# Four-bank PSUM ring, with four weight slabs open, for the output projections of the two attention mixers

A Trainium2 kernel in raw Bass, reviewed for correctness before it was run.

## The reference

~~~python
import jax, jax.numpy as jnp
from jax import lax
import numpy as np
D_MODEL = 1024
BATCH = 1
SEQ = 512
DEPTH = 2
N_MIXERS = 4
HEAD_DIM = 64
N_HEADS = D_MODEL // HEAD_DIM
SWA_KV_HEADS = 4
SWA_WINDOW = 128
SWA_BLOCK = 128
NSA_KV_GROUPS = 2
NSA_CMP_LEN = 32
NSA_CMP_STRIDE = 16
NSA_SEL_LEN = 64
NSA_TOPK = 8
NSA_WINDOW = 512
NSA_QBLOCK = 64
NSA_FORCE_BONUS = 1.0e4
GLA_HEADS = 4
GLA_DK = D_MODEL // 2
GLA_DV = D_MODEL
GLA_GATE_RANK = 16
GLA_TAU = 16.0
GLA_CHUNK = 64
POOL_WINDOWS = (2, 4, 8, 16)
POOL_GROUP = D_MODEL // 4
MEM_LEN = 256
XATTN_HEADS = 4
FFN_DIM = 2816
DN_ALPHA = (2 * DEPTH) ** 0.25
DN_BETA = (8 * DEPTH) ** -0.25
LN_EPS = 1e-5
NEG_INF = -1e30
SWA_IN = N_HEADS * HEAD_DIM + 2 * SWA_KV_HEADS * HEAD_DIM
NSA_IN = N_HEADS * HEAD_DIM + 6 * NSA_KV_GROUPS * HEAD_DIM + 3 * N_HEADS
GLA_IN = 2 * GLA_DK + 2 * GLA_DV + GLA_GATE_RANK
kernel_name = 'hybrid_interleaved_deepnorm_macaron_block'
def layer_norm(x, g, b):
    xf = x.astype(jnp.float32)
    mu = jnp.mean(xf, -1, keepdims=True)
    var = jnp.mean(jnp.square(xf - mu), -1, keepdims=True)
    return ((xf - mu) * lax.rsqrt(var + LN_EPS) * g + b).astype(x.dtype)
def alibi_slopes(n):
    return jnp.exp2(-8.0 * jnp.arange(1, n + 1, dtype=jnp.float32) / n)
def swiglu(x, w_gate, w_up, w_down):
    return (jax.nn.silu(x @ w_gate) * (x @ w_up)) @ w_down
def swa_mixer(x, w_in, sinks, w_out):
    B, S, _ = x.shape
    H, G, d, L = N_HEADS, SWA_KV_HEADS, HEAD_DIM, SWA_BLOCK
    R = H // G
    nb = S // L
    q, k, v = jnp.split(x @ w_in, [H * d, H * d + G * d], axis=-1)
    q = q.reshape(B, nb, L, G, R, d) * d ** -0.5
    k = k.reshape(B, nb, L, G, d)
    v = v.reshape(B, nb, L, G, d)
    prev = lambda t: jnp.concatenate([jnp.zeros_like(t[:, :1]), t[:, :-1]], axis=1)
    kb = jnp.concatenate([prev(k), k], axis=2)
    vb = jnp.concatenate([prev(v), v], axis=2)
    q_abs = jnp.arange(nb)[:, None] * L + jnp.arange(L)[None, :]
    k_abs = jnp.arange(nb)[:, None] * L - L + jnp.arange(2 * L)[None, :]
    dist = q_abs[:, :, None] - k_abs[:, None, :]
    valid = (dist >= 0) & (dist < SWA_WINDOW) & (k_abs[:, None, :] >= 0)
    slopes = alibi_slopes(H).reshape(1, G, R, 1, 1)
    s = jnp.einsum('bnqgrd,bnkgd->bngrqk', q, kb).astype(jnp.float32)
    s = s - slopes * dist[:, None, None].astype(jnp.float32)
    s = jnp.where(valid[:, None, None], s, NEG_INF)
    sink = sinks.astype(jnp.float32).reshape(1, 1, G, R, 1, 1)
    m = jnp.maximum(jnp.max(s, -1, keepdims=True), sink)
    e = jnp.exp(s - m)
    p = e / (jnp.sum(e, -1, keepdims=True) + jnp.exp(sink - m))
    o = jnp.einsum('bngrqk,bnkgd->bnqgrd', p.astype(v.dtype), vb)
    return o.reshape(B, S, H * d) @ w_out
def nsa_mixer(x, w_in, cmp_pos, cmp_w1, cmp_w2, w_out):
    B, S, _ = x.shape
    H, G, d = N_HEADS, NSA_KV_GROUPS, HEAD_DIM
    R = H // G
    L, STR, SL, W, QB = NSA_CMP_LEN, NSA_CMP_STRIDE, NSA_SEL_LEN, NSA_WINDOW, NSA_QBLOCK
    n_cmp = S // STR - 1
    n_sel = S // SL
    topk = min(NSA_TOPK, n_sel)
    f32 = jnp.float32
    splits = [H * d + i * G * d for i in range(7)]
    q, kc, vc, ks, vs, kw, vw, gl = jnp.split(x @ w_in, splits, axis=-1)
    q = q.reshape(B, S, G, R, d) * d ** -0.5
    kv = lambda t: t.reshape(B, S, G, d)
    slopes = alibi_slopes(H).reshape(G, R)
    t_pos = jnp.arange(S)
    def compress(t, pos, w1, w2):
        c = t.reshape(B, S // STR, STR, G, d)
        blocks = jnp.concatenate([c[:, :-1], c[:, 1:]], axis=2) + pos[:, None, :]
        return jax.nn.gelu(jnp.einsum('bnlgd,lde->bnge', blocks, w1)) @ w2
    k_cmp = compress(kv(kc), cmp_pos[0], cmp_w1[0], cmp_w2[0])
    v_cmp = compress(kv(vc), cmp_pos[1], cmp_w1[1], cmp_w2[1])
    blk = jnp.arange(n_cmp) * STR
    dist_c = (t_pos[:, None] - (blk[None, :] + (L - 1) / 2)).astype(f32)
    valid_c = (blk[None, :] + L - 1) <= t_pos[:, None]
    s_c = jnp.einsum('bsgrd,bngd->bgrsn', q, k_cmp).astype(f32) - slopes[:, :, None, None] * dist_c
    p_c = jnp.where(valid_c, jax.nn.softmax(jnp.where(valid_c, s_c, NEG_INF), axis=-1), 0.0)
    o_cmp = jnp.einsum('bgrsn,bngd->bsgrd', p_c.astype(x.dtype), v_cmp)
    sel_start = jnp.arange(n_sel) * SL
    overlap = ((blk[:, None] < sel_start[None, :] + SL) & (blk[:, None] + L > sel_start[None, :])).astype(f32)
    imp = jnp.einsum('bgrsn,nm->bgsm', p_c, overlap)
    cur = t_pos // SL
    j = jnp.arange(n_sel)
    causal_sel = j[None, :] <= cur[:, None]
    forced = (j[None, :] == 0) | (j[None, :] == cur[:, None]) | (j[None, :] == cur[:, None] - 1)
    score = jnp.where(causal_sel, imp + jnp.where(forced, NSA_FORCE_BONUS, 0.0), NEG_INF)
    top_score, sel_idx = lax.top_k(score, topk)
    sel_ok = top_score > 0.5 * NEG_INF
    ks_blocks = kv(ks).reshape(B, n_sel, SL, G, d).transpose(0, 3, 1, 2, 4)
    vs_blocks = kv(vs).reshape(B, n_sel, SL, G, d).transpose(0, 3, 1, 2, 4)
    kw_pad = jnp.pad(kv(kw), ((0, 0), (W, 0), (0, 0), (0, 0)))
    vw_pad = jnp.pad(kv(vw), ((0, 0), (W, 0), (0, 0), (0, 0)))
    b_ix = jnp.arange(B)[:, None, None, None]
    g_ix = jnp.arange(G)[None, :, None, None]
    def query_block(c):
        q0 = c * QB
        qc = lax.dynamic_slice_in_dim(q, q0, QB, axis=1)
        tq = q0 + jnp.arange(QB)
        idx = lax.dynamic_slice_in_dim(sel_idx, q0, QB, axis=2)
        ok = lax.dynamic_slice_in_dim(sel_ok, q0, QB, axis=2)
        k_sel = ks_blocks[b_ix, g_ix, idx]
        v_sel = vs_blocks[b_ix, g_ix, idx]
        kpos = idx[..., None] * SL + jnp.arange(SL)
        dsel = tq[None, None, :, None, None] - kpos
        msel = ok[..., None] & (dsel >= 0)
        s = jnp.einsum('bqgrd,bgqkld->bgrqkl', qc, k_sel).astype(f32)
        s = s - slopes[None, :, :, None, None, None] * dsel[:, :, None].astype(f32)
        s = jnp.where(msel[:, :, None], s, NEG_INF).reshape(B, G, R, QB, topk * SL)
        p = jax.nn.softmax(s, axis=-1).reshape(B, G, R, QB, topk, SL).astype(x.dtype)
        o_sel = jnp.einsum('bgrqkl,bgqkld->bqgrd', p, v_sel)
        kwin = lax.dynamic_slice_in_dim(kw_pad, q0, W + QB, axis=1)
        vwin = lax.dynamic_slice_in_dim(vw_pad, q0, W + QB, axis=1)
        wpos = q0 - W + jnp.arange(W + QB)
        dw = tq[:, None] - wpos[None, :]
        mw = (dw >= 0) & (dw < W) & (wpos[None, :] >= 0)
        sw = jnp.einsum('bqgrd,bkgd->bgrqk', qc, kwin).astype(f32) - slopes[:, :, None, None] * dw.astype(f32)
        pw = jax.nn.softmax(jnp.where(mw, sw, NEG_INF), axis=-1).astype(x.dtype)
        o_win = jnp.einsum('bgrqk,bkgd->bqgrd', pw, vwin)
        return o_sel, o_win
    o_sel, o_win = lax.map(query_block, jnp.arange(S // QB))
    o_sel = jnp.moveaxis(o_sel, 0, 1).reshape(B, S, G, R, d)
    o_win = jnp.moveaxis(o_win, 0, 1).reshape(B, S, G, R, d)
    g = jax.nn.sigmoid(gl.astype(f32)).reshape(B, S, 3, G, R)[..., None]
    o = g[:, :, 0] * o_cmp + g[:, :, 1] * o_sel + g[:, :, 2] * o_win
    return o.astype(x.dtype).reshape(B, S, H * d) @ w_out
def gla_mixer(x, w_in, w_gate2, b_gate, norm_g, w_out):
    B, S, _ = x.shape
    H, C = GLA_HEADS, GLA_CHUNK
    dk, dv = GLA_DK // H, GLA_DV // H
    nc = S // C
    f32 = jnp.float32
    q, k, v, g_lr, r = jnp.split(
        x @ w_in, [GLA_DK, 2 * GLA_DK, 2 * GLA_DK + GLA_DV, 2 * GLA_DK + GLA_DV + GLA_GATE_RANK], axis=-1)
    log_a = jax.nn.log_sigmoid((g_lr @ w_gate2 + b_gate).astype(f32)) / GLA_TAU
    def chunks(t, hd):
        return t.astype(f32).reshape(B, nc, C, H, hd).transpose(1, 0, 3, 2, 4)
    qc = chunks(q, dk) * dk ** -0.5
    kc = chunks(k, dk)
    vc = chunks(v, dv)
    bc = jnp.cumsum(chunks(log_a, dk), axis=3)
    causal = jnp.tril(jnp.ones((C, C), dtype=bool))
    def step(state, inp):
        q_, k_, v_, b_ = inp
        decay = jnp.exp(jnp.where(causal[:, :, None], b_[:, :, :, None, :] - b_[:, :, None, :, :], NEG_INF))
        att = jnp.einsum('bhik,bhjk,bhijk->bhij', q_, k_, decay)
        out = jnp.einsum('bhij,bhjv->bhiv', att, v_) + jnp.einsum('bhik,bhkv->bhiv', q_ * jnp.exp(b_), state)
        b_last = b_[:, :, -1, :]
        state = jnp.exp(b_last)[..., None] * state + jnp.einsum(
            'bhjk,bhjv->bhkv', k_ * jnp.exp(b_last[:, :, None, :] - b_), v_)
        return state, out
    state0 = jnp.zeros((B, H, dk, dv), f32)
    _, o = lax.scan(step, state0, (qc, kc, vc, bc))
    o = o.transpose(1, 0, 3, 2, 4).reshape(B, S, H, dv)
    o = o * lax.rsqrt(jnp.mean(jnp.square(o), -1, keepdims=True) + LN_EPS) * norm_g
    o = o.reshape(B, S, GLA_DV) * jax.nn.silu(r.astype(f32))
    return o.astype(x.dtype) @ w_out
def pool_mixer(x, w_grp, scale):
    B, S, D = x.shape
    ng = len(POOL_WINDOWS)
    xg = x.astype(jnp.float32).reshape(B, S, ng, POOL_GROUP)
    csum = jnp.pad(jnp.cumsum(xg, axis=1), ((0, 0), (1, 0), (0, 0), (0, 0)))
    t = jnp.arange(S)
    pooled = []
    for gi, w in enumerate(POOL_WINDOWS):
        lo = jnp.maximum(t + 1 - w, 0)
        cg = csum[:, :, gi]
        total = cg[:, 1:] - cg[:, lo]
        pooled.append(total / (t + 1 - lo).astype(jnp.float32)[:, None])
    pooled = jnp.stack(pooled, axis=2)
    y = jnp.einsum('bsgc,gce->bsge', pooled - xg, w_grp.astype(jnp.float32)).reshape(B, S, D) * scale
    return y.astype(x.dtype)
def mem_cross_attention(x, mem, w_q, w_kv, w_o):
    B, S, D = x.shape
    M = mem.shape[1]
    Hx = XATTN_HEADS
    dh = D // Hx
    q = (x @ w_q).reshape(B, S, Hx, dh) * dh ** -0.5
    k, v = jnp.split(mem @ w_kv, 2, axis=-1)
    k = k.reshape(B, M, Hx, dh)
    v = v.reshape(B, M, Hx, dh)
    s = jnp.einsum('bshd,bmhd->bhsm', q, k).astype(jnp.float32)
    p = jax.nn.softmax(s, axis=-1).astype(v.dtype)
    o = jnp.einsum('bhsm,bmhd->bshd', p, v).reshape(B, S, D)
    return o @ w_o
def setup_inputs(seed: int = 0) -> dict:
    key = jax.random.key(seed)
    keys = jax.random.split(key, 28)
    D, F, d, H = D_MODEL, FFN_DIM, HEAD_DIM, N_HEADS
    nA, nB, nC, nD = [len(range(k, DEPTH, N_MIXERS)) for k in range(N_MIXERS)]
    L = NSA_CMP_LEN
    def nrm(i, shape, scale):
        return scale * jax.random.normal(keys[i], shape, jnp.float32)
    return {
        'x': nrm(0, (BATCH, SEQ, D), 1.0),
        'mem': nrm(1, (BATCH, MEM_LEN, D), 1.0),
        'ln_g': jnp.ones((DEPTH, 4, D), jnp.float32) + nrm(2, (DEPTH, 4, D), 0.02),
        'ln_b': nrm(3, (DEPTH, 4, D), 0.02),
        'ffn1_w_gate': nrm(4, (DEPTH, D, F), D ** -0.5),
        'ffn1_w_up': nrm(5, (DEPTH, D, F), D ** -0.5),
        'ffn1_w_down': nrm(6, (DEPTH, F, D), DN_BETA * F ** -0.5),
        'ffn2_w_gate': nrm(7, (DEPTH, D, F), D ** -0.5),
        'ffn2_w_up': nrm(8, (DEPTH, D, F), D ** -0.5),
        'ffn2_w_down': nrm(9, (DEPTH, F, D), DN_BETA * F ** -0.5),
        'xattn_w_q': nrm(10, (DEPTH, D, D), D ** -0.5),
        'xattn_w_kv': nrm(11, (DEPTH, D, 2 * D), D ** -0.5),
        'xattn_w_o': nrm(12, (DEPTH, D, D), DN_BETA * D ** -0.5),
        'swa_w_in': nrm(13, (nA, D, SWA_IN), D ** -0.5),
        'swa_sinks': nrm(14, (nA, H), 1.0),
        'swa_w_out': nrm(15, (nA, H * d, D), DN_BETA * D ** -0.5),
        'nsa_w_in': nrm(16, (nB, D, NSA_IN), D ** -0.5),
        'nsa_cmp_pos': nrm(17, (nB, 2, L, d), 0.1),
        'nsa_cmp_w1': nrm(18, (nB, 2, L, d, d), (L * d) ** -0.5),
        'nsa_cmp_w2': nrm(19, (nB, 2, d, d), d ** -0.5),
        'nsa_w_out': nrm(20, (nB, H * d, D), DN_BETA * D ** -0.5),
        'gla_w_in': nrm(21, (nC, D, GLA_IN), D ** -0.5),
        'gla_w_gate2': nrm(22, (nC, GLA_GATE_RANK, GLA_DK), GLA_GATE_RANK ** -0.5),
        'gla_b_gate': nrm(23, (nC, GLA_DK), 0.1),
        'gla_norm_g': jnp.ones((nC, GLA_DV // GLA_HEADS), jnp.float32) + nrm(24, (nC, GLA_DV // GLA_HEADS), 0.02),
        'gla_w_out': nrm(25, (nC, GLA_DV, D), DN_BETA * GLA_DV ** -0.5),
        'pool_w': nrm(26, (nD, len(POOL_WINDOWS), POOL_GROUP, POOL_GROUP), DN_BETA * POOL_GROUP ** -0.5),
        'pool_scale': jnp.ones((nD, D), jnp.float32) + nrm(27, (nD, D), 0.02),
    }
def reference(x, mem, ln_g, ln_b,
              ffn1_w_gate, ffn1_w_up, ffn1_w_down, ffn2_w_gate, ffn2_w_up, ffn2_w_down,
              xattn_w_q, xattn_w_kv, xattn_w_o,
              swa_w_in, swa_sinks, swa_w_out,
              nsa_w_in, nsa_cmp_pos, nsa_cmp_w1, nsa_cmp_w2, nsa_w_out,
              gla_w_in, gla_w_gate2, gla_b_gate, gla_norm_g, gla_w_out,
              pool_w, pool_scale):
    for i in range(DEPTH):
        kind = i % N_MIXERS
        j = i // N_MIXERS
        x = layer_norm(DN_ALPHA * x + 0.5 * swiglu(x, ffn1_w_gate[i], ffn1_w_up[i], ffn1_w_down[i]),
                       ln_g[i, 0], ln_b[i, 0])
        if kind == 0:
            y = swa_mixer(x, swa_w_in[j], swa_sinks[j], swa_w_out[j])
        elif kind == 1:
            y = nsa_mixer(x, nsa_w_in[j], nsa_cmp_pos[j], nsa_cmp_w1[j], nsa_cmp_w2[j], nsa_w_out[j])
        elif kind == 2:
            y = gla_mixer(x, gla_w_in[j], gla_w_gate2[j], gla_b_gate[j], gla_norm_g[j], gla_w_out[j])
        else:
            y = pool_mixer(x, pool_w[j], pool_scale[j])
        x = layer_norm(DN_ALPHA * x + y, ln_g[i, 1], ln_b[i, 1])
        x = layer_norm(DN_ALPHA * x + mem_cross_attention(x, mem, xattn_w_q[i], xattn_w_kv[i], xattn_w_o[i]),
                       ln_g[i, 2], ln_b[i, 2])
        x = layer_norm(DN_ALPHA * x + 0.5 * swiglu(x, ffn2_w_gate[i], ffn2_w_up[i], ffn2_w_down[i]),
                       ln_g[i, 3], ln_b[i, 3])
    return x
_drawn_inputs = setup_inputs
def setup_inputs(seed=0):
    import zlib
    import numpy as np
    out = dict(_drawn_inputs(seed))
    spreads = {}
    factors = {'swa_sinks': 2.918, 'nsa_cmp_pos': 5.17}
    for name, (base, spread) in spreads.items():
        noise = np.random.default_rng([zlib.crc32(name.encode()), seed]).standard_normal(out[name].shape)
        drawn = base * np.exp(spread * noise) if base else spread * noise
        out[name] = __import__('jax').numpy.asarray(drawn.astype(out[name].dtype))
    for name, factor in factors.items():
        out[name] = (out[name] * factor).astype(out[name].dtype)
    return out
~~~

## The kernel before

This version passed the check below.

Parts that the change does not touch are left out, as marked.

~~~python
from contextlib import ExitStack
import numpy as np
import concourse.bass as bass
from concourse import mybir
ALU = mybir.AluOpType
ACT = mybir.ActivationFunctionType
AX = mybir.AxisListType
F32 = mybir.dt.float32
F32R = mybir.dt.float32r
I32 = mybir.dt.int32
P = 128
D = 1024
KC = D // P
SEQ = 512
NT = SEQ // P
MEM = 256
DEPTH = 2
HEADS = 16
FFN = 2816
FPARTS = (8, 7, 7)
NPAIR = sum(FPARTS)
NCMP = SEQ // 16 - 1
EPS = 1e-5
ALPHA = (2 * DEPTH) ** 0.25
MASKED = -1.0e34
EMPTY = -1.0e29
SLOTS = 4
RAW = 3
SLAB = KC * P
NLN = 4 * DEPTH
KEEPS = (2, 3, 6)
X_PARTS = (0, 1, 2, 4, 6, 8)
LAST = (3, 4, 5, 6, 7)
FILL = {0: ((0, 0, 1), (0, 1, 1), (0, 2, 2), (0, 4, 2), (0, 6, 1)),
        1: ((0, 7, 1), (0, 8, 2), (0, 10, 2), (0, 12, 2), (0, 14, 2)),
        2: ((1, 0, 1), (1, 1, 1), (1, 2, 1)),
        3: ((1, 3, 1), (1, 4, 1)),
        4: ((1, 5, 1), (1, 6, 1)),
        5: ((1, 8, 2), (1, 10, 2), (1, 12, 2), (1, 14, 2), (1, 7, 1))}
FILL_BEHIND = {1: (1, 3), 5: (1, 4)}
X_BANK = (6, 4)
FILL_BANK = (5, 7)
TOKENS = {"swa": {0: 1, 1: 2, 2: 3}, "nsa": {1: 2, 3: 3}}
OUT_BANK = (7, 6, 5)
UP_BANK = (2, 3, 4, 5)
FIRST_BANK = (2, 3, 4)
S_BANK = (4, 5, 6)
T_BANK = {"swa": (2, 3), "nsa": (2, 3, 1), "x": (2, 3)}
O_BANK = {"swa": (0, 1), "nsa": (0,), "x": (0, 1)}
Q_BANK = 7
B_MEAN, B_RSTD, B_SHIFT, B_VAR = 0, 1, 2, 3
def head_pairs(kind):
    if kind == "swa":
        return [(i, i + 4) if e == 0 else (8 + i, 12 + i) for i in range(4) for e in range(2)]
    return [(c, c + 8) for c in range(8)]
def slope(head):
    return float(2.0 ** (-8.0 * (head + 1) / HEADS))
class Stage:
    def __init__(self, kind, layer, ln):
        self.kind, self.layer, self.ln = kind, layer, ln
        self.up, self.out, self.fill = [], [], []
        self.slab, self.fill0, self.sem = {}, 0, {}
        self.within = [(0, k) for k in range(KC - 2)]
        self.early = [(1, k) for k in range(KC - 2)] + [(j, KC - 2) for j in range(2)] + [(2, k) for k in range(KC - 1)]
        self.keeps = ln in KEEPS
    def x_at(self, t, bank, j):
        return bank[X_BANK[j % 2]][:] if len(self.fill) == 5 else t[:, j, :]
class Unit:
    def __init__(self, n, p, half, br, g, idx, i, width):
        self.n, self.p, self.half, self.br, self.g, self.idx, self.i, self.width = n, p, half, br, g, idx, i, width
class Turn:
    def __init__(self, m, p, br, g, parts, at, need):
        self.m, self.p, self.br, self.g, self.parts, self.at, self.need = m, p, br, g, parts, at, need
class Mixer:
    BEHIND = 2
    def __init__(self, kind):
        self.kind, self.pairs = kind, head_pairs(kind)
        lag = 6 if kind == "swa" else 7
        self.units, self.turns, self.values, self.base = [], [], [], []
        g = 0
        for p in range(8):
            self.base.append(len(self.units))
            first = len(self.values)
            for br in (("swa",) if kind == "swa" else ("sel", "cmp", "win")):
                n0 = len(self.units)
                if br == "cmp":
                    self.units.append(Unit(n0, p, None, br, None, 0, None, 256))
                    self.turn(p, br, None, [(None, 0)], n0 + lag + 3, n0)
# ... lines 89 to 103 left out
                g += 1
            self.values[first:] = sorted(self.values[first:], key=lambda v: v[-1].at)
        self.base.append(len(self.units))
        self.turns.sort(key=lambda t: (t.at, t.m))
# ... lines 108 to 119 left out
    def on_act(self, m):
        return self.kind == "nsa" and m % 2 == 0
    def copies(self, m):
        return sum(self.on_act(k) == self.on_act(m) for k in range(m + 1))
# ... lines 124 to 129 left out
    def reciprocals(self, u):
        return sum(v.br == "cmp" or v.idx % 2 for v in self.units[:u.n + 1]) + (u.br != "cmp" and u.idx % 2 == 0)
    def queries(self, j):
        return list(range(j, min(j + 2, NT))) if self.kind == "swa" else list(range(j, NT))
# ... lines 134 to 146 left out
    def q_rounded(self, n):
        at = {"swa": (5, 3), "nsa": (13, 12)}[self.kind]
        return [p + 1 for p in range(7) if n == self.base[p] + at[p > 0]]
    def q_rest(self, n):
        at = {"swa": (6, 4), "nsa": (15, 14)}[self.kind]
        return [p + 1 for p in range(7) if n == self.base[p] + at[p > 0]]
def kv_order(kind):
    return ["ks0", "ks1", "q0", "v0", "v1"] if kind == "swa" else ["kc", "vc", "ks", "kw", "q0", "vs", "vw", "gl"]
def plan():
# ... lines 156 to 160 left out
    for ln in range(NLN):
        layer, which = divmod(ln, 4)
        kind = ("ffn", ("swa", "nsa")[layer % 2], "x", "ffn")[which]
        st = Stage(kind, layer, ln)
        st.fill0 = fills
        if kind == "ffn":
            for nf in FPARTS:
                st.up.append([(slab(), slab()) for _ in range(nf)])
                st.out.append([slab(nf) for _ in range(KC)])
        elif kind == "x":
            st.slab = {f"q{c}": slab() for c in range(KC)}
            st.out.append([slab() for _ in range(KC)])
# ... lines 173 to 181 left out
def build(nc, io):
# ... lines 183 to 185 left out
    with ExitStack() as ctx:
        def sb(name, shape, dt=F32):
            return ctx.enter_context(nc.sbuf_tensor(name, shape, dt))
        def sem(name):
            return ctx.enter_context(nc.semaphore(name))
# ... lines 191 to 200 left out
        with nc.sbuf_tensor("ra", [P, 4096], F32R) as ra:
            pass
        rf = sb("rf", [P, 4096])
        with nc.sbuf_tensor("pt", [P, 4, SEQ], F32R) as pt:
# ... lines 205 to 253 left out
        bank = [ctx.enter_context(nc.psum_tensor(f"bank{i}", [P, 512], F32)) for i in range(8)]
# ... lines 255 to 297 left out
        for st in stages:
# ... lines 299 to 302 left out
            else:
                names = ("khi", "klo", "vhi", "vlo", "qhi", "qlo", "s", "add", "p", "rinv", "pn", "t", "ta", "td",
                         "pv", "ohi", "olo", "chain")
                if st.kind == "nsa":
                    names += ("stk", "stk2", "c1", "bsb", "hsum", "gelu", "c2", "chi", "clo", "gexp", "gate",
                              "zero", "post", "gated")
            st.sem = {k: sem(f"{k}_{st.ln}") for k in names}
        mixers = {k: Mixer(k) for k in ("swa", "nsa")}
        final = stages[-1]
        block = ctx.enter_context(nc.Block())
# ... lines 313 to 322 left out
        def based(st, j):
            return KC * len([n for n in range(1, st.ln) if n - 1 not in KEEPS]) + j + 1
        def out_reads(st, part, j):
            before = sum(KC * (len(s.out) - 1) + 1 for s in stages[:st.ln])
            return before + KC * part + j + 1
# ... lines 328 to 355 left out
        def _(pool):
# ... lines 357 to 389 left out
                                   base=-1, pattern=[[1, 256]], channel_multiplier=-1).then_inc(dist_ready, 1)
                pool.memset(cd[:, :, NCMP:NCMP + 1], EMPTY).then_inc(dist_ready, 1)
                pool.wait_ge(consts_in, 64)
                pool.tensor_scalar(nsinks[:], sinks[:], -1.0, None, ALU.mult).then_inc(sinks_neg, 1)
            def base(st, j):
                pool.tensor_tensor(t[:, j, :], x_hi[:, j, :].bitcast(F32), x_lo[:, j, :].bitcast(F32),
                                   ALU.add).then_inc(base_in, 1)
            def ffn(st):
                for part in range(len(FPARTS)):
                    for n, (gate, up) in enumerate(st.up[part]):
                        feed(up + 2)
                        if st.ln == 0 and part == 0 and n == 4:
                            masks()
                        if st.ln == 0 and part == 1 and n == 1:
                            memory_split(1)
                        if part == 0 and st.ln - 1 not in KEEPS and st.ln and n >= 2 and n < 6:
                            if n == 2:
                                pool.wait_ge(x_ready, KC * (st.ln + 1))
                            base(st, 2 * (n - 2))
                            base(st, 2 * (n - 2) + 1)
                    for s in st.out[part]:
                        feed(s + 3)
            def out_bases(st, scratch, count, load=None):
                first = st.out[0][0]
                feed(first + 2)
                pool.wait_ge(scratch, count)
                for j in range(KC):
                    base(st, j)
                    if j == 2 or j >= 4:
                        feed(first + max(j, 3))
                if load:
                    memory_split(load)
                feed(st.out[0][-1] + 3)
            def memory_split(n):
                pool.wait_ge(mem_hi_ready, n)
                pool.tensor_tensor(mem_lo, mem_raw, mem_hi.bitcast(F32), ALU.subtract).then_inc(mem_lo_ready, 1)
            def mixer(st):
                z, M = st.sem, mixers[st.kind]
                order = kv_order(st.kind)
                if st.kind == "nsa":
                    pool.wait_ge(slab_done, st.slab[order[0]])
                    pool.memset(kcmp.bitcast(F32), 0.0).then_inc(z["zero"], 1)
                    for n in range(2):
                        pool.memset(hsum[n], 0.0).then_inc(z["zero"], 1)
                    pool.wait_ge(x_ready, KC * (st.ln + 1))
                    pool.memset(vcmp, 0.0).then_inc(z["zero"], 1)
                    pool.wait_ge(cmp_in, 32)
                    for n in range(2):
                        pool.tensor_copy(stack[n][:, 1024:1056], cpos[:, 32 * n:32 * n + 32]).then_inc(z["stk"], 1)
                feed(st.slab["q1"] + (1 if st.kind == "swa" else 0))
                for n in range(M.n + 1):
                    if st.kind == "nsa" and n in (7, 9):
                        feed(st.slab["q2" if n == 7 else "q3"])
                    for p, k in M.q_chunks(n):
# ... lines 444 to 480 left out
            def norm(st):
                first = (st.fill[-1][2] if st.fill else st.out[-1])[-1] + 1
                for j in range(KC):
                    if j == 0:
                        feed(first + (2 if len(st.fill) < 3 else 1))
                    elif j == 1:
                        feed(first + 2)
                    elif j == 6:
                        feed(first + 3)
                    pool.wait_ge(x_full, kept(stages[st.ln + 1], j))
                    pool.tensor_tensor(x_lo[:, j, :], t[:, j, :], x_hi[:, j, :].bitcast(F32),
                                       ALU.subtract).then_inc(x_ready, 1)
            for st in stages:
                if st.kind == "ffn":
                    ffn(st)
                elif st.kind == "x":
                    cross(st)
                else:
# ... lines 499 to 508 left out
        def _(act):
# ... lines 510 to 534 left out
            def memory_round(n):
                act.wait_ge(mem_in, 16 * n)
                act.activation(mem_hi, mem_raw, ACT.Copy).then_inc(mem_hi_ready, 1)
            def ffn(st):
                z = st.sem
                def gate(part, n, pair):
# ... lines 541 to 547 left out
                def hi(n, pair):
                    act.wait_ge(z["hidden"], pair + 1)
                    act.activation(h_hi[:, n, :], hidden[pair % 2], ACT.Copy).then_inc(z["hhi"], 1)
                pair = 0
                for part, nf in enumerate(FPARTS):
# ... lines 553 to 566 left out
            def square_chunk(st, j):
                n0 = KC * st.ln
                if j == 2:
                    act.activation(scratch1, eps[:, 0:1], ACT.Sqrt).then_inc(root_ready, 1)
                act.wait_ge(dev, n0 + j + 1)
                if j >= 2:
                    act.wait_ge(qsum_ready, 7 * st.ln + max(j - 2, 1))
# ... lines 574 to 637 left out
            def q_round(st, M, p, b):
                z = st.sem
                for half in range(2):
                    r = slice(64 * half, 64 * half + 64)
                    dst = (h_hi, h_lo)[half]
                    act.activation(dst[r, 6 + p % 2, :], b[r, :], ACT.Copy,
                                   scale=0.125 / slope(M.pairs[p][half])).then_inc(z["qhi"], 1)
# ... lines 645 to 648 left out
            def mixer(st):
# ... lines 650 to 680 left out
                    for n in range(2):
                        act.wait_ge(z["hsum"], n + 1)
                        act.activation(ch1[n][0:64, :], hsum[n][0:64, :], ACT.Gelu_apprx_tanh).then_inc(z["gelu"], 1)
                    act.wait_ge(z["c2"], 1)
                    act.wait_ge(z["zero"], 4)
                    act.activation(kcmp[:, 0, :, 0:NCMP],
                                   bank[4][:, 0:64].rearrange("p (g n) -> p g n", g=2)[:, :, 0:NCMP],
                                   ACT.Copy).then_inc(z["chi"], 1)
                    act.wait_ge(z["c2"], 2)
                    for b in range(2):
                        for g in range(2):
                            r = slice(32 * g, 32 * g + 32)
                            act.activation(vcmp[64 * b + 32 * g:64 * b + 32 * g + 32, P * b + 64 * g:P * b + 64 * g + 64],
                                           bank[6][r, 0:64], ACT.Copy).then_inc(z["chi"], 1)
                    values_nsa(st, 0)
                    feed(sl["q1"])
                    values_nsa(st, 1)
                act.wait_ge(dist_ready, 5)
                for n in range(M.end):
                    for p, k in M.q_chunks(n):
                        if k == 4:
                            feed(sl[f"q{p}"] + 3 if p < 7 else st.out[0][0] + 2)
                    if n < M.n:
                        exponentials(st, M, M.units[n])
                    if st.kind == "nsa" and n in TOKENS["nsa"]:
                        values_nsa(st, TOKENS["nsa"][n])
                    if st.kind == "swa" and n == max(TOKENS["swa"]):
                        act.wait_ge(slab_done, sl["v1"] + 1)
                        act.activation(vals[:, :, 0:2, :].rearrange("p b i d -> p i b d"),
                                       bank[0][:].rearrange("p (i b d) -> p i b d", i=2, b=2), ACT.Copy).then_inc(z["vhi"], 1)
                    if st.kind == "nsa" and n in (5, 7):
                        feed(sl["q2" if n == 5 else "q3"])
                    turned(st, M, n)
                    for p in M.q_rounded(n):
                        act.wait_ge(slab_done, sl[f"q{p}"] + 1)
                        q_round(st, M, p, bank[Q_BANK])
                    for p in range(8):
                        v = M.last_value(p)
                        if M.after[v] + 1 == n:
                            act.wait_ge(z["pv"], v + 1)
                            act.activation(h_hi[:, p, :], bank[M.o_bank(p)][:], ACT.Copy).then_inc(z["ohi"], 1)
                memory_in()
                out_squares(st, 2 if st.kind == "swa" else 3)
            def values_nsa(st, k):
                z = st.sem
                i = NT - 1 - k
                src = bank[(7, 0, 1, 2)[k]]
                if k < NT - 1:
                    act.wait_ge(z["post"], k + 1)
# ... lines 730 to 753 left out
            def cross(st):
                z, sl = st.sem, st.slab
                def q_copy(c):
# ... lines 757 to 759 left out
                    act.wait_ge(slab_done, sl[f"q{c}"] + 1)
                    act.activation(h_hi[:, 4 + 2 * (h % 2) + f, :], b[:], ACT.Copy, scale=1 / 16).then_inc(z["qhi"], 1)
                def turned(h, j):
                    act.wait_ge(z["t"], 2 * h + j + 1)
# ... lines 764 to 768 left out
                for h in range(4):
# ... lines 770 to 783 left out
                    if h < 2:
                        q_copy(2 * h + 5)
                    elif h == 2:
                        feed(st.out[0][0] + 3)
                    for f in range(2):
                        act.wait_ge(z["pv"], 2 * h + f + 1)
                        act.activation(h_hi[:, 2 * h + f, :], bank[O_BANK["x"][f]][:], ACT.Copy).then_inc(z["ohi"], 1)
                out_squares(st)
            for st in stages:
                if st.kind == "ffn":
                    ffn(st)
                elif st.kind == "x":
                    cross(st)
                else:
                    mixer(st)
                norm(st)
                if st.ln == 1:
                    act.dma_start(cpos[:], io["cmp_pos"]).then_inc(cmp_in, 16)
                    act.wait_ge(mem_lo_ready, 2)
                    act.dma_start(f2[:, 2048:4096], io["cmp_w1"]).then_inc(cmp_in, 16)
        @block.vector
        def _(dve):
            dve.wait_ge(iota_done, 3)
            dve.tensor_copy(dist[:, 0:512], dist_i[:, 0:512]).then_inc(dist_f, 1)
            dve.tensor_scalar(dist[:, 512:640], dist_i[:, 512:640], 15.5, None, ALU.add).then_inc(dist_f, 1)
            dve.tensor_copy(dist[:, 640:896], dist_i[:, 640:896]).then_inc(dist_f, 1)
            def remainder(s):
                dve.wait_ge(hi_ready, s + 1)
                dve.tensor_tensor(w_lo[:, slot(s), :], w_raw[:, s % RAW, :], w_hi[:, slot(s), :].bitcast(F32),
                                  ALU.subtract).then_inc(lo_dve, 1)
            for k in range(KC):
                dve.wait_ge(xhi_ready, k + 1)
                dve.tensor_tensor(x_lo[:, k, :], t[:, k, :], x_hi[:, k, :].bitcast(F32),
                                  ALU.subtract).then_inc(x_ready, 1)
                if k == 0:
                    remainder(0)
            def out_chunk(st, part, j):
                b = bank[OUT_BANK[j % 3]]
                n0 = KC * st.ln
                parts = len(st.out)
                last = part == parts - 1
                tj = t[:, j, :]
                if part == 0 and st.ln - 1 in KEEPS:
                    dve.wait_ge(x_full, kept(st, j))
                elif part == 0 and st.ln:
                    dve.wait_ge(base_in, based(st, j))
                if not last:
                    dve.wait_ge(slab_done, st.out[part][j] + 1)
                    if part == 0:
                        dve.scalar_tensor_tensor(out=tj, in0=tj, scalar=ALPHA, in1=b[:], op0=ALU.mult,
                                                 op1=ALU.add).then_inc(out_free, 1)
                    else:
                        dve.wait_ge(out_free, out_reads(st, part - 1, j))
                        dve.tensor_tensor(tj, tj, b[:], ALU.add).then_inc(out_free, 1)
                    return
                if part:
                    dve.wait_ge(out_free, out_reads(st, part - 1, j))
                if j == 0:
                    dve.wait_ge(slab_done, st.out[part][0] + 1)
                    if part == 0:
                        dve.scalar_tensor_tensor(out=tj, in0=tj, scalar=ALPHA, in1=b[:], op0=ALU.mult,
                                                 op1=ALU.add).then_inc(out_free, 1)
                    else:
                        dve.tensor_tensor(tj, tj, b[:], ALU.add).then_inc(out_free, 1)
                    dve.wait_ge(shift_ready, st.ln + 1)
                    dve.tensor_tensor(tj, tj, bank[B_SHIFT][:], ALU.subtract).then_inc(dev, 1)
                    return
                if part == 0:
# ... lines 852 to 858 left out
                dve.wait_ge(upre, 7 * st.ln + j)
                dve.tensor_tensor(tj, tj, b[:], ALU.add).then_inc(dev, 1)
                dve.wait_ge(dev, n0 + j + 1)
                sofar = bank[B_MEAN][:]
                if j == 1:
# ... lines 864 to 879 left out
            def norm(st):
# ... lines 881 to 939 left out
                fill(len(st.fill))
            def ffn(st):
                z = st.sem
                def hid(part, n, pair):
# ... lines 944 to 981 left out
            def mixer(st):
# ... lines 983 to 1040 left out
                def biased(u):
# ... lines 1042 to 1057 left out
                    if u.n >= ring:
                        dve.wait_ge(z["p"], u.n - ring + 1)
                    w = u.width
                    h = M.pairs[u.p][u.half]
# ... lines 1062 to 1074 left out
                for n in range(M.end):
# ... lines 1076 to 1094 left out
                    for p in range(8):
                        if M.after[M.last_value(p)] + 1 == n:
                            dve.wait_ge(z["ohi"], p + 1)
                            dve.tensor_tensor(h_lo[:, p, :], bank[M.o_bank(p)][:],
                                              h_hi[:, p, :].bitcast(F32), ALU.subtract).then_inc(z["olo"], 1)
                for j in range(KC):
                    out_chunk(st, 0, j)
            def cross(st):
# ... lines 1103 to 1112 left out
                for h in range(4):
# ... lines 1114 to 1129 left out
                    for f in range(2):
                        dve.wait_ge(z["ohi"], 2 * h + f + 1)
                        dve.tensor_tensor(h_lo[:, 2 * h + f, :], bank[O_BANK["x"][f]][:],
                                          h_hi[:, 2 * h + f, :].bitcast(F32), ALU.subtract).then_inc(z["olo"], 1)
                for j in range(KC):
                    out_chunk(st, 0, j)
            for st in stages:
                if st.kind == "ffn":
                    ffn(st)
                elif st.kind == "x":
                    cross(st)
                else:
# ... lines 1142 to 1144 left out
        def _(pe):
            def chunk(s, dst, m_hi, m_lo, k, n, moving=SEQ):
                w = slice(k * P, (k + 1) * P)
                if k == 0:
# ... lines 1149 to 1154 left out
            def product(s, dst, m_hi, m_lo, n):
                for k in range(n):
                    chunk(s, dst, m_hi, m_lo, k, n)
            def together(st, group):
                behind = 2
# ... lines 1160 to 1214 left out
                pe.wait_ge(hi_ready, s + 1)
                for k in range(KC):
                    pe.matmul(dst, w_hi[:, slot(s), k * P:(k + 1) * P], x_hi[:, k, :], start=k == 0, stop=False)
                for k in range(KC):
                    pe.matmul(dst, w_hi[:, slot(s), k * P:(k + 1) * P], x_lo[:, k, :], start=False, stop=False)
                wait_lo(pe, s)
                for k in range(KC):
                    last = pe.matmul(dst, w_lo[:, slot(s), k * P:(k + 1) * P], x_hi[:, k, :], start=False,
                                     stop=k == KC - 1)
                last.then_inc(slab_done, 1)
            def token_major(ss, b, i, src_hi, src_lo, width):
                a = slot(ss[0])
                assert a + len(ss) <= SLOTS
                rows = slice(i * P, (i + 1) * P)
                for k in range(KC):
                    w = slice(k * P, (k + 1) * P)
                    hi, lo = w_hi[:, a:a + len(ss), w], w_lo[:, a:a + len(ss), w]
                    dst = b.rearrange("p (s d) -> p s d", d=P)
                    pe.matmul(dst, src_hi[:, k, rows], hi, start=k == 0, stop=False)
                    pe.matmul(dst, src_lo[:, k, rows], hi, start=False, stop=False)
                    last = pe.matmul(dst, src_hi[:, k, rows], lo, start=False, stop=k == KC - 1)
                return last
            def out_slab(st, part, j, chunks):
                z = st.sem
                last = part == len(st.out) - 1
                s, n = st.out[part][j], (FPARTS[part] if st.kind == "ffn" else KC)
                h0 = sum(FPARTS[:part])
                for k in chunks:
                    if k == 0 and j >= 3:
                        if not last:
                            pe.wait_ge(out_free, out_reads(st, part, j - 3))
                        elif j == 3:
                            pe.wait_ge(out_free, out_reads(st, part, 0))
                        else:
                            pe.wait_ge(dev, KC * st.ln + j - 2)
                    if k == 0 and j < 3 and part:
                        pe.wait_ge(out_free, out_reads(st, part - 1, (6, 7, 5)[j]))
                    if j == 0 or (st.kind != "ffn" and j < 3):
                        pe.wait_ge(z["hlo"] if st.kind == "ffn" else z["olo"], h0 + k + 1)
                    chunk(s, bank[OUT_BANK[j % 3]][:], h_hi, h_lo, k, n)
            def fill_slabs(st, m, chunks=range(KC)):
                lay, c, ss = st.fill[m]
                b = bank[FILL_BANK[m % 2]]
                if m >= 2:
                    pe.wait_ge(fill_lo, st.fill0 + m - 1)
                elif m == 0:
                    pe.wait_ge(mem_lo_ready, 1 if st.ln == 0 else 3 if st.ln == 5 else 2)
                    pe.wait_ge(dev, KC * st.ln + 6)
                elif chunks[0] == 0:
                    pe.wait_ge(dev, KC * st.ln + 7)
                if c < KC:
                    for n, s in enumerate(ss):
                        for k in chunks:
                            chunk(s, b[:, MEM * n:MEM * (n + 1)], mem_hi, mem_lo, k, KC)
                    return
                for s in ss:
                    wait_lo(pe, s)
                for i in range(2):
                    if 4 * i in chunks:
                        last = token_major(ss, b[:, 256 * i:256 * i + 256], i, mem_hi, mem_lo, 256)
                if KC - 1 in chunks:
                    last.then_inc(slab_done, 2)
            def warm(n):
                for _ in range(n):
                    pe.matmul(bank[4][:, 0:P], ones[:], ones[:], start=True, stop=True)
            def norm(st):
# ... lines 1281 to 1283 left out
                if st is final:
                    total = dtotal
                    pe.wait_ge(dsum_ready, 7 * st.ln + 6)
                    pe.matmul(bank[B_MEAN][:], ones[:], dsum, start=True, stop=False)
                    pe.wait_ge(dev, KC * (st.ln + 1))
                    pe.matmul(bank[B_MEAN][:], ones[:], t[:, KC - 1, :], start=False, stop=True).then_inc(mean_rep, 1)
                elif not st.fill:
                    warm(6)
                pe.wait_ge(dsum_ready, 7 * st.ln + 7)
# ... lines 1293 to 1315 left out
            def shift(st):
                pe.wait_ge(pool_set, 6)
                pe.wait_ge(out_free, out_reads(st, len(st.out) - 1, 0))
                pe.matmul(bank[B_SHIFT][:], ones8[:], t[:, 0, :], start=True, stop=True).then_inc(shift_ready, 1)
            def out(st, part, begun):
                n = FPARTS[part] if st.kind == "ffn" else KC
                for j in range(KC):
                    out_slab(st, part, j, range(begun.get(j, 0), n))
                    if j == 1 and part == len(st.out) - 1:
                        shift(st)
            def ffn(st):
                z = st.sem
                pair = 0
                for part, nf in enumerate(FPARTS):
                    for n in range(nf):
# ... lines 1331 to 1339 left out
                        else:
# ... lines 1341 to 1346 left out
                            if part and n < 2 and (2 * pair + 1) % 4 == 3:
                                pe.wait_ge(out_free, out_reads(st, part - 1, 5))
                            product(up, bank[UP_BANK[(2 * pair + 1) % 4]][:], x_hi, x_lo, KC)
                        pair += 1
# ... lines 1351 to 1356 left out
            def q_chunk(st, M, p, k):
                if k == 0:
                    pe.wait_ge(st.sem["qlo"], 2 * p)
                    if p == 1 and st.kind == "nsa":
                        pe.wait_ge(st.sem["gexp"], 1)
                chunk(st.slab[f"q{p}"], bank[Q_BANK][:], x_hi, x_lo, k, KC)
# ... lines 1363 to 1410 left out
            def values(st, M, v):
# ... lines 1412 to 1423 left out
                begin, end = v == M.first_value(p), v == M.last_value(p)
                ring = len(O_BANK[st.kind])
                if begin and p >= ring:
                    pe.wait_ge(z["olo"], p - ring + 1)
                elif begin and p == 0 and st.kind == "swa":
                    pe.wait_ge(z["vhi"], 1)
                    pe.wait_ge(z["vlo"], 1)
                elif begin and p == 0:
                    pe.wait_ge(z["vhi"], NT)
                    pe.wait_ge(z["chi"], 5)
# ... lines 1434 to 1447 left out
            def mixer(st):
# ... lines 1449 to 1484 left out
                for n in range(M.end):
                    if n < M.n:
                        scores(st, M, M.units[n])
                    if n in TOKENS[st.kind]:
                        tokens(st, TOKENS[st.kind][n])
                    for p, k in M.q_chunks(n):
                        q_chunk(st, M, p, k)
                    if n in M.within:
                        if n == M.within[0]:
                            pe.wait_ge(z["qlo"], 16)
                        for j, k in st.within[:1]:
                            out_slab(st, 0, j, range(k, k + 1))
                        st.within = st.within[1:]
                    for tn in M.turns:
                        if tn.at == n:
                            turn(st, M, tn)
                    if n == M.n:
                        pe.wait_ge(z["add"], M.n)
                    if n >= M.n:
                        early(st, 1)
                    for v in range(len(M.values)):
                        if M.after[v] == n:
                            values(st, M, v)
                    if n >= M.n:
                        early(st, 1)
                early(st, 15)
                out(st, 0, {0: 7, 1: 7, 2: 7})
            def tokens(st, k):
                sl = st.slab
                if st.kind == "swa":
                    last = token_major([sl["v0"], sl["v1"]], bank[k // 2][:, 256 * (k % 2):256 * (k % 2) + 256], k, x_hi, x_lo,
                                       256)
                    if k == NT - 1:
                        last.then_inc(slab_done, 2)
                    return
                last = token_major([sl["vs"], sl["vw"], sl["gl"]], bank[(7, 0, 1, 2)[k]][:, 0:384], NT - 1 - k, x_hi, x_lo,
                                   384)
                if k == NT - 1:
                    last.then_inc(slab_done, 3)
                else:
                    last.then_inc(st.sem["post"], 1)
            def early(st, count):
                for j, k in st.early[:count]:
                    out_slab(st, 0, j, range(k, k + 1))
                st.early = st.early[count:]
            def cross(st):
                z, sl = st.sem, st.slab
                alone(st, sl["q0"], bank[2][:])
                product(sl["q1"], bank[3][:], x_hi, x_lo, KC)
                product(sl["q2"], bank[4][:], x_hi, x_lo, KC)
                fill_banks(st)
# ... lines 1536 to 1539 left out
                def scores_x(h, v):
                    b = bank[(5, 4)[v % 2]]
                    if h:
                        pe.wait_ge(z["p"], 2 * v - 2)
                    elif v == 1:
                        pe.wait_ge(z["qlo"], 3)
                    for i in range(2):
                        r = slice(P * (2 * (v % 2) + i), P * (2 * (v % 2) + i) + P)
                        o = b[:, MEM * i:MEM * i + MEM]
                        for f in range(2):
                            at = 4 + 2 * (h % 2) + f
                            c = 2 * h + f
                            pe.matmul(o, h_hi[:, at, r], memk[:, 0, c, :], start=f == 0, stop=False)
                            pe.matmul(o, h_lo[:, at, r], memk[:, 0, c, :], start=False, stop=False)
                            last = pe.matmul(o, h_hi[:, at, r], memk[:, 1, c, :], start=False, stop=f == 1)
                    last.then_inc(z["s"], 1)
                def turn_x(h, j):
# ... lines 1557 to 1577 left out
                for h in range(4):
# ... lines 1579 to 1581 left out
                    if h < 2:
                        q(2 * h + 4)
                    elif h == 2:
                        pe.wait_ge(z["qlo"], 7)
                        out_slab(st, 0, 0, range(0, 4))
# ... lines 1587 to 1595 left out
                    if h < 2:
                        q(2 * h + 5)
                    elif h == 2:
                        out_slab(st, 0, 1, range(2, 4))
                    else:
# ... lines 1601 to 1604 left out
            for st in stages:
                if st.kind == "ffn":
                    ffn(st)
                elif st.kind == "x":
                    cross(st)
                else:
# ... lines 1611 to 1615 left out
def lay_out(a):
    w8, w7 = [], []
    mem_slabs = [slabs(w) for w in a["xattn_w_kv"]]
    def ffn(i, gate, up, down):
        g, u = slabs(a[gate][i]), slabs(a[up][i])
        at = 0
# ... lines 1622 to 1674 left out
def kernel(**inputs):
# ... lines 1676 to 1679 left out
    io = {k: nc.dram_tensor(k + "_dram", v.shape, mybir.dt.from_np(v.dtype), kind="ExternalInput").ap()
          for k, v in arrays.items()}
    io["out"] = nc.dram_tensor("out_dram", (P, KC, SEQ), F32, kind="ExternalOutput").ap()
# ... lines 1683 to 1686 left out
~~~

## The change

The output projection of the swa and nsa stages now rotates through four PSUM banks, 7, 6, 5 and 4, instead of three. Bank 4 is free once the last scores have been biased. A fourth output slab can therefore run chunks 0 to 6 on the tensor engine while the last head pairs are still being finished. The weight feeds on ScalarE and GpSimd are moved up so that the fourth slab is present in time, and the ring waits in `out_slab` follow the ring length. The ffn and cross-attention stages keep three banks.

~~~diff
--- before.py
+++ after.py
@@ -40,9 +40,9 @@
 FILL_BEHIND = {1: (1, 3), 5: (1, 4)}
 X_BANK = (6, 4)
 FILL_BANK = (5, 7)
 TOKENS = {"swa": {0: 1, 1: 2, 2: 3}, "nsa": {1: 2, 3: 3}}
-OUT_BANK = (7, 6, 5)
+OUT_BANK = {"ffn": (7, 6, 5), "x": (7, 6, 5), "swa": (7, 6, 5, 4), "nsa": (7, 6, 5, 4)}
 UP_BANK = (2, 3, 4, 5)
 FIRST_BANK = (2, 3, 4)
 S_BANK = (4, 5, 6)
 T_BANK = {"swa": (2, 3), "nsa": (2, 3, 1), "x": (2, 3)}
@@ -60,9 +60,10 @@
         self.kind, self.layer, self.ln = kind, layer, ln
         self.up, self.out, self.fill = [], [], []
         self.slab, self.fill0, self.sem = {}, 0, {}
         self.within = [(0, k) for k in range(KC - 2)]
-        self.early = [(1, k) for k in range(KC - 2)] + [(j, KC - 2) for j in range(2)] + [(2, k) for k in range(KC - 1)]
+        self.early = [(1, k) for k in range(KC - 2)] + [(j, KC - 2) for j in range(2)]
+        self.early += [(j, k) for j in (2, 3) for k in range(KC - 1)]
         self.keeps = ln in KEEPS
     def x_at(self, t, bank, j):
         return bank[X_BANK[j % 2]][:] if len(self.fill) == 5 else t[:, j, :]
 class Unit:
@@ -410,9 +411,9 @@
                     for s in st.out[part]:
                         feed(s + 3)
             def out_bases(st, scratch, count, load=None):
                 first = st.out[0][0]
-                feed(first + 2)
+                feed(first + (2 if st.kind == "x" else 3))
                 pool.wait_ge(scratch, count)
                 for j in range(KC):
                     base(st, j)
                     if j == 2 or j >= 4:
@@ -701,8 +702,10 @@
                         if k == 4:
                             feed(sl[f"q{p}"] + 3 if p < 7 else st.out[0][0] + 2)
                     if n < M.n:
                         exponentials(st, M, M.units[n])
+                    if n == M.n:
+                        feed(st.out[0][3])
                     if st.kind == "nsa" and n in TOKENS["nsa"]:
                         values_nsa(st, TOKENS["nsa"][n])
                     if st.kind == "swa" and n == max(TOKENS["swa"]):
                         act.wait_ge(slab_done, sl["v1"] + 1)
@@ -817,9 +820,9 @@
                                   ALU.subtract).then_inc(x_ready, 1)
                 if k == 0:
                     remainder(0)
             def out_chunk(st, part, j):
-                b = bank[OUT_BANK[j % 3]]
+                b = bank[OUT_BANK[st.kind][j % len(OUT_BANK[st.kind])]]
                 n0 = KC * st.ln
                 parts = len(st.out)
                 last = part == parts - 1
                 tj = t[:, j, :]
@@ -1235,24 +1238,25 @@
                     last = pe.matmul(dst, src_hi[:, k, rows], lo, start=False, stop=k == KC - 1)
                 return last
             def out_slab(st, part, j, chunks):
                 z = st.sem
+                ring = len(OUT_BANK[st.kind])
                 last = part == len(st.out) - 1
                 s, n = st.out[part][j], (FPARTS[part] if st.kind == "ffn" else KC)
                 h0 = sum(FPARTS[:part])
                 for k in chunks:
-                    if k == 0 and j >= 3:
+                    if k == 0 and j >= ring:
                         if not last:
-                            pe.wait_ge(out_free, out_reads(st, part, j - 3))
-                        elif j == 3:
+                            pe.wait_ge(out_free, out_reads(st, part, j - ring))
+                        elif j == ring:
                             pe.wait_ge(out_free, out_reads(st, part, 0))
                         else:
-                            pe.wait_ge(dev, KC * st.ln + j - 2)
+                            pe.wait_ge(dev, KC * st.ln + j - ring + 1)
                     if k == 0 and j < 3 and part:
                         pe.wait_ge(out_free, out_reads(st, part - 1, (6, 7, 5)[j]))
-                    if j == 0 or (st.kind != "ffn" and j < 3):
+                    if j == 0 or (st.kind != "ffn" and j < ring):
                         pe.wait_ge(z["hlo"] if st.kind == "ffn" else z["olo"], h0 + k + 1)
-                    chunk(s, bank[OUT_BANK[j % 3]][:], h_hi, h_lo, k, n)
+                    chunk(s, bank[OUT_BANK[st.kind][j % ring]][:], h_hi, h_lo, k, n)
             def fill_slabs(st, m, chunks=range(KC)):
                 lay, c, ss = st.fill[m]
                 b = bank[FILL_BANK[m % 2]]
                 if m >= 2:
@@ -1506,10 +1510,10 @@
                         if M.after[v] == n:
                             values(st, M, v)
                     if n >= M.n:
                         early(st, 1)
-                early(st, 15)
-                out(st, 0, {0: 7, 1: 7, 2: 7})
+                early(st, 22)
+                out(st, 0, {0: 7, 1: 7, 2: 7, 3: 7})
             def tokens(st, k):
                 sl = st.slab
                 if st.kind == "swa":
                     last = token_major([sl["v0"], sl["v1"]], bank[k // 2][:, 256 * (k % 2):256 * (k % 2) + 256], k, x_hi, x_lo,
~~~

## The check

The check is the build for the chip, then a run in the instruction-level simulator with its race detector on. The run must end, and the outputs must be finite and agree with the reference within bounds. The ways it can end:

A. it passes
B. a data race: two accesses to the same memory (SBUF, PSUM or DRAM) that nothing orders, a PSUM bank conflict among them
C. a semaphore race: a wait that different increments can meet, or an increment or clear that is not ordered with a wait and can change what the wait sees
D. deadlock or hang: instructions wait on each other for ever, whether the build finds the cycle, the simulator stops, or the run times out
E. NaN or inf turns up in an output or on the way
F. wrong values: finite, but they differ from the reference by more than the check allows
G. a read of memory that was never written or still holds another tile's data, or an access out of bounds
H. the build refuses the kernel: no space, an operand or instruction that the hardware rules do not allow, or a check of the builder such as low-precision accumulation
I. the chip stops the program with an error

## The review, before the run

The new mapping for swa and nsa is j = 0..7 → banks 7, 6, 5, 4, 7, 6, 5, 4. It was 7, 6, 5, 7, 6, 5, 7, 6.

**Reuse inside the ring: safe.**
- j=4 (bank 7) waits for `out_reads(st, part, 0)`, which is chunk 0's read.
- j=5, 6 and 7 wait for `dev` ≥ n0+2, n0+3 and n0+4 through `KC * st.ln + j - ring + 1`. Those counts cover the reads of chunks 1, 2 and 3, the earlier owners of banks 6, 5 and 4.
- For ring 3 the formula reduces to the old `j - 2`.

**Bank 4 against scores: safe.** `S_BANK` includes 4. The first chunk of slab 3 comes from `early`, after `pe.wait_ge(z["add"], M.n)`. That wait already protected banks 5 and 6.

**Inputs of slab 3: safe.** `j < ring` keeps the `olo` wait for slab 3. The early list has 6+2+7+7 = 22 entries, drained by `early(st, 22)`. `out` then starts slabs 0 to 3 at chunk 7. No new chunk needs more than `olo` 7.

**Weight slots: safe as far as shown.** With S the first output slab, S..S+3 fill all four slots, and S+4 needs only slab S to finish, which `out` does first. ScalarE feeds S+3 at `n == M.n`, after q7 is done, and GpSimd follows with `feed(first + 3)`. The raw buffer for S+3 needs the remainder of S, which the `within` chunks already require earlier. A cycle looks unlikely.

**`X_BANK` (6, 4) in the norm: safe.** Normalised x needs statistics over all eight chunks, so the reads of j=5 (bank 6) and j=7 (bank 4) come first. In the norm `warm` also writes bank 4, but only when `st.fill` is empty; ln 1 and ln 5 both have fills.

**Fill banks: least trust.** `FILL_BANK = (5, 7)` and the waits in `fill_slabs` are unchanged.
- Fill 0 writes bank 5 with `start` at its first chunk, after `pe.wait_ge(dev, KC * st.ln + 6)`. That count says chunks 0 to 5 have been read.
- In the old ring j=5 was the last owner of bank 5, so n0+6 was exact. Fill 1 in bank 7 waited for n0+7, exact for j=6.
- In the new ring j=6 is the last owner of bank 5. VectorE reads it in `dve.tensor_tensor(tj, tj, b[:], ALU.add).then_inc(dev, 1)`, which raises `dev` to n0+7.
- Fill 0 therefore waits one count short. It may overwrite columns of bank 5 (0 to 255 in ln 1) while VectorE still has to read chunk 6. Fill 1 in bank 7 is safe, since j=4 is now its last owner.
- This concerns ln 1 and ln 5, the mixer stages, both of which have entries in `FILL`.

Other orderings that might cover it:
- Tensor-engine program order puts slab 7 first, but that slab waits only for `dev` n0+4.
- `mem_lo_ready` comes from GpSimd after the bases and the S+7 feed, neither of which depends on chunk 6.
- The weights of fill 0 (S+8) need slab S+4 finished, not VectorE's read of chunk 6. If ScalarE happened to round S+8 or the memory only after squaring chunk 6, the order would exist by accident. Those lines are not shown, and GpSimd's feed order suggests both come earlier.
- The full-sum wait `dsum_ready 7 * st.ln + 7` would cover it, but `elif not st.fill: warm(6)` indicates that fill 0 runs before that wait. The partial `dev` counts would be pointless otherwise.

In time, slab 7's 24 matmuls probably give VectorE room to read chunk 6, so the values may well be right. The happens-before edge is still missing, and a race detector should report a tensor-engine write against a VectorE read in bank 5. The Trainium skill's PSUM page also says that PSUM must be guarded by bank and quadrant with semaphores.

**Numerics and shapes:** per-slab accumulation order and operands are unchanged.

Chances: A 0.15, B 0.75, C 0.02, D 0.03, E 0.005, F 0.025, G 0.01, H 0.005, I 0.005.

Forecast: B.

## The result

The version failed with a data race.

~~~text
PsumBankConflict: PSUM bank conflict (core 0): PE WRITE(bank5) and the earlier DVE READ(bank5) both use PSUM bank 5, partitions 0-31, and nothing orders them: the earlier instruction is DVE instruction #398 and engine PE is only synchronized with DVE instructions through #394. Two engines may not access one 2048-byte PSUM bank within the same 32-partition quadrant at the same time, reads included and whether or not their bytes overlap (here partitions 0-127 on DVE and 0-127 on PE): the bank is one single-ported RAM per partition and the hardware does not arbitrate. On trn2 the NEFF runs to completion and NRT reports TRAINIUM_NC_ERROR_TYPE_PSUM_COLLISION (NRT_EXEC_COMPLETED_WITH_ERR, code 1004), a colliding read can return corrupted data and a colliding Activation or DVE write is mostly dropped; measured for every pairing of a PE write, an Activation read or write and a DVE read or write in one block, clean across quadrants and across banks. Order the two with a semaphore wait, or put them on different banks. (neuron-cc's scheduler fences such pairs, in a pass concourse does not run; Tile serializes the accesses to each PSUM bank.)
Prior Instruction I-6081 : DVE TensorTensor wait:S[upre]>=13 out=[dt.float32@t_set+3072:[[4096, 128], [1, 512]]] in=[dt.float32@t_set+3072:[[4096, 128], [1, 512]], dt.float32@bank5_set:[[512, 128], [1, 512]]] op=AluOpType.add  update:S[dev]++1
Current Instruction I-11601 :  PE Matmult wait:S[lo_ready]>=95 out=[dt.float32@bank5_set:[[512, 128], [1, 256]]] in=[dt.float32r@ra_set:[[4096, 128], [1, 256]], dt.float32r@w_hi_set+3072:[[4096, 128], [1, 128]]] start_tensor_calc=True stop_tensor_calc=False tile_size=(128, 128) tile_position=(0, 0) 
~~~

## The repair

A later version passed the same check. Against the failing version:

~~~diff
--- before.py
+++ after.py
@@ -1257,19 +1257,19 @@
                         pe.wait_ge(z["hlo"] if st.kind == "ffn" else z["olo"], h0 + k + 1)
                     chunk(s, bank[OUT_BANK[st.kind][j % ring]][:], h_hi, h_lo, k, n)
             def fill_slabs(st, m, chunks=range(KC)):
                 lay, c, ss = st.fill[m]
                 b = bank[FILL_BANK[m % 2]]
                 if m >= 2:
                     pe.wait_ge(fill_lo, st.fill0 + m - 1)
                 elif m == 0:
                     pe.wait_ge(mem_lo_ready, 1 if st.ln == 0 else 3 if st.ln == 5 else 2)
-                    pe.wait_ge(dev, KC * st.ln + 6)
+                    pe.wait_ge(dev, KC * st.ln + 7)
                 elif chunks[0] == 0:
                     pe.wait_ge(dev, KC * st.ln + 7)
                 if c < KC:
                     for n, s in enumerate(ss):
                         for k in chunks:
                             chunk(s, b[:, MEM * n:MEM * (n + 1)], mem_hi, mem_lo, k, KC)
                     return
                 for s in ss:
                     wait_lo(pe, s)
~~~

## Why

**The fault.** The change gives swa and nsa a ring of four: `OUT_BANK = {..., "swa": (7, 6, 5, 4), "nsa": (7, 6, 5, 4)}`, indexed by `j % ring`. The owners of bank 5 move as follows:

| Ring | Chunks in bank 5 | `dev` after the last read |
|---|---|---|
| (7, 6, 5) | j = 2, 5 | n0+6 |
| (7, 6, 5, 4) | j = 2, 6 | n0+7 |

Here n0 is `KC * st.ln`, and in the last part, for j from 1 on, chunk j's read raises `dev` to n0+j+1 (for j=0 the subtraction after the read does). `fill_slabs` was not changed. Its fill 0 writes `FILL_BANK[0]`, which is bank 5, after `pe.wait_ge(dev, KC * st.ln + 6)`. That count is exact for the old ring and one short for the new one.

**The message fits by arithmetic.**
- The earlier instruction waits for `S[upre]>=13`. The code waits for `7 * st.ln + j`, and 13 = 7·1 + 6, so this is ln 1 (swa), chunk 6.
- Its output `t_set+3072` is 6·512, again chunk 6. It reads bank 5 and does `S[dev]++1`, to n0+7. It is `dve.tensor_tensor(tj, tj, b[:], ALU.add).then_inc(dev, 1)`.
- The later instruction is a start matmul, 256 columns wide, at the beginning of bank 5. An output slab would write 512 columns. Fill 0 of ln 1 is `(0, 7, 1)`: one slab, into `b[:, MEM * n:MEM * (n + 1)]` with n = 0 and `MEM = 256`.
- The tensor engine is synchronised with VectorE only through #394, and the read is #398. That agrees with a wait that ends at chunk 5.

In code order the tensor engine issues slab 7 between slab 6 and fill 0. Slab 7's wait on `dev` is for n0+4 only, so that wait adds no order with the read of chunk 6. The matmul's remaining printed wait, on `lo_ready`, did not supply the order either.

**The repair.** One line changes: fill 0 now waits for `KC * st.ln + 7`. That value is reached only when chunk 6 has been read, so the edge that the tool found missing now exists. This is a cure and does not merely quiet the checker. No other line changes, and the repaired version passes with the four-bank ring, the longer early list and the earlier feeds in place. Those parts therefore needed no correction to pass this check.

**Side effects.** The same line serves every stage with fills. For ln 0, 2, 3 and 4 the ring still has three banks and n0+6 was enough, so fill 0 now waits for one chunk more than it must. A wait that depends on the stage kind, n0+7 for the mixers and n0+6 elsewhere, would avoid that (not run). Fill 1 keeps n0+7. In the mixers the last owner of bank 7 is now j=4, so that wait asks for more than its bank needs.

**Not settled.** ln 5 (nsa) has the same ring and a fill 0, so by the code its wait was one count short too, but the run stopped at ln 1. Which VectorE instruction #394 is cannot be counted out, because part of `out_chunk` is left out. Whether the values would have come out right is not known either.

## On a chip

It could do harm: by the Trainium skill's PSUM page, a TensorE write and a VectorE read in one bank and quadrant at the same time raise `PSUM_COLLISION`, the run ends with status 1004, and the read can return wrong data. Even without overlap in time, a fill that ran first would overwrite part of chunk 6's sums, as the code shows. Whether the two would meet on a chip depends on timing that no run shows.

## The review in hindsight

The review was right in letter, place and mechanism. The step that decided it was to recompute the last owner of each bank for a consumer outside the ring: "In the new ring j=6 is the last owner of bank 5", set against the unchanged n0+6. It then looked for edges that could supply the order by accident: slab 7's `dev` wait, `mem_lo_ready`, and the weight slots.

Two links rested on lines that are left out: ScalarE's rounding, which the review named as not shown, and the place of fill 0 before the full `dsum_ready` wait, which it inferred from `elif not st.fill: warm(6)`. The tool's "only synchronized with DVE instructions through #394" closes both. Its remark that timing may keep the values right is still untested.

## What to carry to other kernels

When a ring of PSUM banks changes length, list the last owner of every bank again and compare it with every later user of that bank, including code that the change does not touch. A wait count written as a bare number, such as `+ 6`, may encode the old owner. Program order on the writing engine does not order it behind another engine's read; some wait must reach the count that this read raises, or a count that is itself ordered after the read.
